# A change to a kernel

A Trainium2 kernel in raw Bass. Each change is traced through the code before it is run; then its result is given, and at the end why.

## The inputs

From the reference program:

~~~python
D_MODEL = 1024
BATCH = 1
SEQ = 256
DEPTH = 2
EPS = 1e-6
ROPE_THETA = 10000.0
D_FF = 2816
CONV_K = 4
BLOCK = 128
D_MIX = 2 * D_MODEL
SSD_WIDTH = D_MIX // 2
SSD_HEAD_DIM = 64
SSD_HEADS = SSD_WIDTH // SSD_HEAD_DIM
SSD_GROUPS = 2
SSD_STATE = 128
SSD_CONV_DIM = SSD_WIDTH + 2 * SSD_GROUPS * SSD_STATE
SSD_CHUNK = 128
ML_WIDTH = D_MIX - SSD_WIDTH
ML_HEADS = 4
ML_V_DIM = ML_WIDTH // ML_HEADS
ML_QK_DIM = ML_V_DIM // 2
ML_CHUNK = 128
HY_SPLITS = (SSD_WIDTH, SSD_CONV_DIM, SSD_HEADS, ML_HEADS * ML_QK_DIM, ML_HEADS * ML_QK_DIM,
             ML_WIDTH, ML_WIDTH, ML_HEADS, ML_HEADS)
HY_IN = sum(HY_SPLITS)
ATT_HEAD_DIM = 64
ATT_HEADS = D_MODEL // ATT_HEAD_DIM
IDX_HEADS = ATT_HEADS // 2
IDX_DIM = ATT_HEAD_DIM
TOPK_MAX = 256
SA_SPLITS = (ATT_HEADS * ATT_HEAD_DIM, ATT_HEAD_DIM, ATT_HEAD_DIM, IDX_HEADS * IDX_DIM, IDX_DIM, IDX_HEADS)
SA_IN = sum(SA_SPLITS)
N_EVEN = (DEPTH + 1) // 2
N_ODD = DEPTH // 2
GRID_W = 64
NA_HEADS = 8
NA_HEAD_DIM = 64
def setup_inputs(seed=0):
    out = dict(first_inputs(seed))
    for name, value in second_inputs(seed + 1).items():
        if name != "x":
            out[name + "_2"] = value
    return out
def setup_inputs(seed=0):
    import zlib
    import numpy as np
    out = dict(_drawn_inputs(seed))
    spreads = {}
    factors = {'hy_conv_b': 2.89,
     'hy_d_skip': 3.611,
     'hy_igate_bias': 64.0,
     'hy_mlstm_norm': 3.438,
     'sa_q_norm': 8.0,
     'sa_k_norm': 8.0,
     'na_q_norm_2': 8.0,
     'na_k_norm_2': 8.0,
     'na_rpb_2': 5.971,
     'gla_gf_up_2': 2.669,
     'gla_gf_bias_2': 22.546,
     'gla_gb_bias_2': 43.04,
     'gla_out_norm_2': 3.886,
     'mla_cq_norm_2': 8.0,
     'mla_ckv_norm_2': 8.0,
     'mla_q_norm_2': 8.0,
     'mla_k_norm_2': 8.0,
     'ffn2_norm_2': 2.696,
     'gla_gb_up_2': 8.0}
    for name, (base, spread) in spreads.items():
        noise = np.random.default_rng([zlib.crc32(name.encode()), seed]).standard_normal(out[name].shape)
        drawn = base * np.exp(spread * noise) if base else spread * noise
        out[name] = __import__('jax').numpy.asarray(drawn.astype(out[name].dtype))
    for name, factor in factors.items():
        out[name] = (out[name] * factor).astype(out[name].dtype)
    return out
~~~

## The kernel

This version passes the check below. Parts that the changes do not touch are left out, as marked.

~~~python
from contextlib import ExitStack
import concourse.bass as bass
import numpy as np
from concourse import mybir
F32 = mybir.dt.float32
F32R = mybir.dt.float32r
BF16 = mybir.dt.bfloat16
I32 = mybir.dt.int32
ALU = mybir.AluOpType
ACT = mybir.ActivationFunctionType
AX = mybir.AxisListType
P = 128
S = 256
TT = S // P
D = 1024
KD = D // P
# ... lines 17 to 21 left out
SLOTS = 4
LEAD = 3
SLOT = 2048
COLS = 256
# ... lines 26 to 60 left out
MLA_H, MLA_NOPE, MLA_R, MLA_DV = 4, 128, 64, 128
# ... lines 62 to 72 left out
N_GA, N_GB = 96, 94
# ... lines 74 to 89 left out
def constants():
# ... lines 91 to 104 left out
    half = MLA_R // 2
# ... lines 106 to 115 left out
    def __call__(self, sem, n=1):
# ... lines 117 to 132 left out
        self.see, self.banks, self.piece = Tally(), Banks(), 0
# ... lines 134 to 139 left out
def two_blocks(nc, A, out):
    with ExitStack() as ctx:
        def sb(name, shape, dt=F32, where=ctx):
            return where.enter_context(nc.sbuf_tensor(name, shape, dt))
        def sem(name):
            return ctx.enter_context(nc.semaphore(name))
        xT = sb("xT", [P, KD, S])
        hT = sb("hT", [P, 2, KD, S], F32R)
# ... lines 148 to 161 left out
        gain = sb("gain", [P, N_GA + N_GB])
# ... lines 163 to 165 left out
        zeros = sb("zeros", [P, P], BF16)
# ... lines 167 to 170 left out
        squares = sb("squares", [P, 2048])
# ... lines 172 to 181 left out
        x_tok = squares[:, :].rearrange("p (a d) -> p a d", a=TT)
        gdec = sb("gdec", [P, 2, 2, 4])
        heads4 = sb("heads4", [ML_H, 1])
        acc = ctx.enter_context(nc.psum_tensor("acc", [P, 4, 512], F32))
        bank = ctx.enter_context(nc.psum_tensor("bank", [P, 4, 512], F32))
# ... lines 187 to 193 left out
        ctx.enter_context(nc.sbuf_tensor("later_room", [P, TT * SSD_W + ML_H * S], F32))
# ... lines 195 to 231 left out
        with ExitStack() as m:
# ... lines 233 to 280 left out
            g_raw = acc[:, 2:4, :].rearrange("p d (a n) -> p d a n", a=TT)
            ke = mix[:, 0, :].rearrange("p (d a n) -> p d a n", d=2, a=TT)
            gst = soft[:, :, :, :].rearrange("p n a s -> p (n a s)").rearrange("p (d j n v) -> p d j n v", d=2, j=2, n=3)
            am = squares[:, 0:512].rearrange("p (d a n) -> p d a n", d=2, a=TT)
            glT = mix[0:16, 1, 0:512].rearrange("p (d s) -> p d s", d=2)
            gl_rows = mix[0:17, 1, 0:512].rearrange("p (d s) -> p d s", d=2)
            gqT, gkT = (squares[:, n:n + 512].rearrange("p (j s) -> p j s", j=2) for n in (1024, 1536))
            a_in = squares[:, 1024:2048].rearrange("p (h a n) -> p h a n", h=GLA_H, a=TT)
        raw_in = [sem(f"raw_in{i}") for i in range(SLOTS)]
        hi_ready, lo_ready = sem("hi_ready"), sem("lo_ready")
        flip_hi = sem("flip_hi")
        full = [sem(f"bank_full{i}") for i in range(4)]
# ... lines 293 to 298 stand in the diff
        sa_flip, sa_flipped, sa_value = sem("sa_flip_full"), sem("sa_flipped"), sem("sa_value_full")
        sa_out_hi, sa_out_lo = sem("sa_out_hi"), sem("sa_out_lo")
        sa_mask, sa_diag_made, sa_summed = sem("sa_mask_ready"), sem("sa_diag_made"), sem("sa_index_summed")
# ... lines 302 to 325 left out
        acc_full, acc_taken = sem("acc_full"), sem("acc_taken")
        x_ready, hT_hi, hT_ready = sem("x_ready"), sem("hT_hi"), sem("hT_ready")
        x_squares, sums_ready, sums_full = sem("x_squares"), sem("sums_ready"), sem("sums_full")
# ... lines 329 to 346 left out
        steps = {n: sem(f"{n}_step") for n in ("pe", "act", "dve", "pool", "sp")}
# ... lines 348 to 359 left out
        def acc_pair(b):
            return acc[:, b, :].rearrange("p (k s) -> p k s", k=2)
# ... lines 362 to 376 left out
        def load(t, src):
# ... lines 378 to 382 left out
            t.e.dma_start(dst, src).then_inc(raw_in[n % SLOTS], 16)
# ... lines 384 to 391 left out
        def split_hi(t, n):
            if n < len(PIECES):
                size = PIECES[n]
                t.e.wait_ge(raw_in[n % SLOTS], 16 * (n // SLOTS + 1))
                t.e.activation(part_hi[:, n % SLOTS, 0:size], raw[:, n % SLOTS, 0:size], ACT.Copy).then_inc(hi_ready, 1)
        def split_lo(t, n):
            if n < len(PIECES):
                size = PIECES[n]
                t.e.wait_ge(hi_ready, n + 1)
                t.e.tensor_tensor(part_lo[:, n % SLOTS, 0:size], raw[:, n % SLOTS, 0:size],
                                  part_hi[:, n % SLOTS, 0:size].bitcast(F32), ALU.subtract).then_inc(lo_ready, 1)
# ... lines 403 to 405 left out
        def next_lo(t):
            t.piece += 1
            split_lo(t, t.piece - 1 + LEAD)
        def through(t):
            return SLOTS + t.piece
        def arrived(t):
            n = t.piece
            t.piece += 1
            t.e.wait_ge(lo_ready, n + 1)
            return n % SLOTS
        def slot_cols(s, part, w=COLS):
            return parts[part][:, s, 0:KD * w].rearrange("p (k c) -> p k c", k=KD)
        def slot_rows(s, part, n=D):
            return parts[part][:, s, 0:2 * n].rearrange("p (k c) -> p k c", k=2)
        PASSES = ((0, 0), (0, 1), (1, 0))
# ... lines 421 to 428 stand in the diff
        def split_hi_opening(t, g):
            t.e.wait_ge(raw_in[0] if g else first_raw, 16)
            t.e.activation(opening_half(part_hi, g), opening_half(raw, g), ACT.Copy).then_inc(hi_ready if g else first_hi, 1)
        def split_lo_opening(t, g):
            t.e.wait_ge(hi_ready if g else first_hi, 1)
            t.e.tensor_tensor(opening_half(part_lo, g), opening_half(raw, g), opening_half(part_hi, g).bitcast(F32),
                              ALU.subtract).then_inc(lo_ready if g else first_lo, 1)
        def ffn_sync(t, wg, wu, wd):
# ... lines 437 to 440 left out
            if t.piece == 1:
                t.e.wait_ge(x_in[1], 16)
# ... lines 443 to 450 left out
        def up_banks(c, which):
            return (acc if c % 2 else bank)[:, 2 * which:2 * which + 2, :]
        def high_of(banks):
            return banks[:, :, 0:S]
        def low_of(banks):
# ... lines 456 to 465 stand in the diff
                        mm = pe.matmul(tiles[:, f, :].rearrange("p (h s) -> p h s", h=2),
                                       slot_cols(s, 0)[:, k, f * P:(f + 1) * P], hT[:, :, k, :], start=(first and k == 0),
                                       stop=(not first and k == KD - 1), skip_group_check=True)
                return mm
            def narrow(first):
                for f in range(2):
                    for k in range(KD):
                        mm = pe.matmul(tiles[:, f, 0:S], slot_cols(s, 1)[:, k, f * P:(f + 1) * P], hT[:, 0, k, :],
                                       start=(first and k == 0), stop=(not first and k == KD - 1), skip_group_check=True)
                return mm
            if narrow_first:
                narrow(True)
                mm = wide(False)
            else:
                wide(True)
                if between:
                    between()
                mm = narrow(False)
            mm.then_inc(piece_done, 1)
        def ffn_up_first(t, s, hi_k, both_k):
            pe = t.e
            def narrow(f, ks):
                for k in ks:
                    if f == 0:
                        hi_k(k)
                    pe.matmul(up_banks(0, 0)[:, f, 0:S], slot_cols(s, 1)[:, k, f * P:(f + 1) * P], hT[:, 0, k, :],
                              start=(k == 0), stop=False, skip_group_check=True)
            def both(f, ks):
                for k in ks:
                    if f == 0:
                        both_k(k)
                    mm = pe.matmul(up_banks(0, 0)[:, f, :].rearrange("p (h s) -> p h s", h=2),
                                   slot_cols(s, 0)[:, k, f * P:(f + 1) * P], hT[:, :, k, :], start=False,
                                   stop=(k == KD - 1), skip_group_check=True)
# ... lines 500 to 507 left out
                    mm = both(f, (k,))
            mm.then_inc(piece_done, 1)
        def ffn_up_opening(t, hi_k, both_k):
# ... lines 511 to 532 stand in the diff
                mm = pe.matmul(acc[:, d // 2, (d % 2) * S:(d % 2 + 1) * S], rows_hl(w)[:, d * P:(d + 1) * P], moving(g),
                               start=(first and d % 2 == 0 and g + w == 0), stop=(last and g == 1),
                               skip_group_check=True)
            return mm
        def ffn_down(t, b, s, k0, k1, split_end):
            pe = t.e
            tiles = down_banks(b)
            narrow_first = (3 * b + k0 // 8) % 2 == 0
            def wide(f, first):
                for k in range(k0, k1):
                    mm = pe.matmul(tiles[:, f, :].rearrange("p (h s) -> p h s", h=2),
                                   slot_cols(s, 0)[:, k - k0, f * P:(f + 1) * P], ff[:, :, k, :], start=(first and k == 0),
                                   stop=(not first and k == FF_K - 1), skip_group_check=True)
                return mm
            def narrow(f, first):
                for k in range(k0, k1):
                    mm = pe.matmul(tiles[:, f, 0:S], slot_cols(s, 1)[:, k - k0, f * P:(f + 1) * P], ff[:, 0, k, :],
                                   start=(first and k == 0), stop=(not first and k == FF_K - 1), skip_group_check=True)
# ... lines 551 to 556 left out
            elif narrow_first:
# ... lines 558 to 567 left out
        def ffn_tensor(t, k):
            pe = t.e
            all_taken(t)
            if k == 0:
# ... lines 572 to 581 stand in the diff
                    if c == 1 and which == 1:
                        pe.wait_ge(up_out, done + 1)
                        if k == 0:
                            flip_gains_tensor(t)
                        root_row_tensor(t, bank[:, 3, :])
                    if c > 1:
                        pe.wait_ge(up_out if which else gate_out, done + c - 1)
                    if c == 2 and which == 1:
                        pe.wait_ge(root_row_ready, t.roots)
                    ffn_up(t, c, s, which)
            last_of_acc, last_of_bank = done + CHUNKS - 1, done + CHUNKS
            room = ((gate_out, last_of_acc), (gate_out, last_of_bank), (up_out, last_of_bank), (up_out, last_of_acc))
            for b in range(4):
                for j, (k0, k1) in enumerate(DOWN_KS):
                    s = arrived(t)
# ... lines 597 to 604 left out
        def out_flip_tensor(t, b):
            pe = t.e
            for k in range(2):
                if b == 3 and k == 0:
                    pe.wait_ge(first_ready, 8)
                else:
                    pe.wait_ge(x_ready, 4 * STAGES + b + 1)
# ... lines 612 to 616 left out
        def ffn_scalar(t, k):
            act = t.e
            p = t.piece
            for c in range(CHUNKS):
                n = CHUNKS * k + c
                v = silu_gate[:, c % 2, :]
                act.wait_ge(piece_done, SLOTS + p + 2 * c + 1)
# ... lines 624 to 627 left out
                act.activation(low_rows[:, 0, :, :], low_of(up_banks(c, 0)), ACT.Copy).then_inc(gate_low, 1)
# ... lines 629 to 632 left out
                act.wait_ge(piece_done, SLOTS + p + 2 * c + 2)
                if c:
                    act.wait_ge(up_out, n)
                act.activation(low_rows[:, 1, :, :], low_of(up_banks(c, 1)), ACT.Copy).then_inc(up_low, 1)
# ... lines 637 to 651 left out
        def ffn_down_scalar(t, at):
            act = t.e
            def high(k):
                act.activation(hT[:, 0, k, :], xT[:, k, :], ACT.Copy, scale=gain[:, at + k:at + k + 1]).then_inc(hT_hi, 1)
            def low_out(f0, f1):
                act.activation(down_rows[:, f0:f1, :], low_of(down_banks(b))[:, f0:f1, :], ACT.Copy).then_inc(down_low, 1)
            for b in range(4):
# ... lines 659 to 662 left out
                if b < 3:
                    act.wait_ge(piece_done, SLOTS + t.piece + 1)
                    low_out(0, 2)
                    next_hi(t)
                    act.wait_ge(x_ready, t.see(x_ready))
# ... lines 668 to 670 left out
                else:
                    act.wait_ge(first_ready, t.see(first_ready))
                    if at is not None:
                        high(2 * b)
                    act.wait_ge(x_ready, t.see(x_ready))
                    if at is not None:
                        high(2 * b + 1)
                if at is not None:
                    act.activation(square_rows[:, b, :, :], xT[:, 2 * b:2 * b + 2, :], ACT.Square).then_inc(x_squares, 1)
            next_hi(t)
            if at is None:
                x_out_scalar(t, 3)
        def x_out_scalar(t, b):
            for n, w in ((0, P), (1, P)) if b == 3 else ((0, S),):
                c = b * S + n * P
                t.e.wait_ge(out_full, b + 1 + n)
                t.e.activation(x_tok[:, :, c:c + w], down_banks(b)[:, n, 0:TT * w].rearrange("p (a c) -> p a c", a=TT),
                               ACT.Copy).then_inc(x_token, 1)
        def ffn_vector(t, k):
            dve = t.e
            p = t.piece
            for c in range(CHUNKS):
                n = CHUNKS * k + c
                v = silu_gate[:, c % 2, :].rearrange("p (f s) -> p f s", f=2)
# ... lines 695 to 701 stand in the diff
                    dve.wait_ge(gate_out, n + 1)
                    dve.tensor_tensor(v, v, root_rows(2), ALU.mult).then_inc(gate_scaled, 1)
                    next_lo(t)
# ... lines 705 to 710 stand in the diff
                    dve.wait_ge(gate_out, n + 1)
                    dve.tensor_tensor(v, v, root_rows(2), ALU.mult).then_inc(gate_scaled, 1)
                dve.wait_ge(up_out, n + 1)
# ... lines 714 to 720 left out
                dve.tensor_tensor(ff[:, 1, 2 * c:2 * c + 2, :], v, ff[:, 0, 2 * c:2 * c + 2, :].bitcast(F32), ALU.subtract)\
# ... lines 722 to 724 left out
        def ffn_down_vector(t, at):
            dve = t.e
            def added(k0, k1, sig):
                v, f0, f1 = xT[:, k0:k1, :], k0 % 2, k0 % 2 + k1 - k0
# ... lines 729 to 740 left out
            def low(k):
                dve.wait_ge(hT_hi, t.see(hT_hi))
                dve.scalar_tensor_tensor(hT[:, 1, k, :], xT[:, k, :], gain[:, at + k:at + k + 1],
                                         hT[:, 0, k, :].bitcast(F32), ALU.mult, ALU.subtract).then_inc(hT_ready, 1)
            for b in range(4):
                next_lo(t)
                next_lo(t)
                if b < 3:
                    dve.wait_ge(piece_done, SLOTS + t.piece + 1)
# ... lines 750 to 754 left out
                else:
# ... lines 756 to 759 left out
                    dve.wait_ge(piece_done, SLOTS + t.piece + 1)
# ... lines 761 to 763 left out
                if at is not None:
                    dve.wait_ge(x_squares, t.see(x_squares))
# ... lines 766 to 768 left out
            if at is not None:
                dve.tensor_tensor(sums[:, :], squares[:, 0:S], squares[:, S:2 * S], ALU.add).then_inc(sums_ready, 1)
            next_lo(t)
        def acc_is_free(t):
            t.e.wait_ge(acc_taken, 4 * t.acc_uses)
            t.e.wait_ge(root_row_ready, t.roots)
            t.acc_uses += 1
        def hT_waits(t):
            n, m = t.see(hT_ready, KD) - KD, t.see(hT_hi, KD) - KD
            return lambda k: t.e.wait_ge(hT_hi, m + k + 1), lambda k: t.e.wait_ge(hT_ready, n + k + 1)
        def root_col_tensor(t, out):
            pe = t.e
            pe.wait_ge(sums_ready, t.see(sums_ready))
            for a in range(TT):
                mm = pe.matmul(out[:, a:a + 1], sums[:, a * P:(a + 1) * P], one_col[:, :], start=True, stop=True)
            mm.then_inc(sums_full, 1)
# ... lines 785 to 792 left out
        def pre_scalar(t, at):
            act = t.e
            for b in range(4):
                act.wait_ge(x_ready, t.see(x_ready))
                for k in (2 * b, 2 * b + 1):
                    act.activation(hT[:, 0, k, :], xT[:, k, :], ACT.Copy, scale=gain[:, at + k:at + k + 1])\
                        .then_inc(hT_hi, 1)
            act.activation(squares[:, :], xT[:, :, :].rearrange("p k s -> p (k s)"), ACT.Square).then_inc(x_squares, 1)
            if t.piece:
                next_hi(t)
        def root_row_scalar(t):
            act = t.e
            act.wait_ge(root_row_full, t.see(root_row_full))
            act.activation(root_row[:, :], acc[:, 1, 0:S], ACT.Copy).then_inc(root_row_ready, 1)
            act.wait_ge(root_row_ready, t.see(root_row_ready))
        def acc_filled(t, b, all_told=False):
            if b < 3 or all_told:
                t.e.wait_ge(acc_full, t.see(acc_full))
            else:
                t.e.wait_ge(piece_done, SLOTS + t.piece + 2)
        def add_vector(t, b, scale):
            dve = t.e
            acc_filled(t, b, scale is None)
            v = xT[:, 2 * b:2 * b + 2, :]
            if scale is None:
                ins = dve.tensor_copy(v, acc_pair(b))
            else:
                ins = dve.scalar_tensor_tensor(v, acc_pair(b), scale, v, ALU.mult, ALU.add)
            ins.then_inc(x_ready, 1)
            dve.wait_ge(x_ready, t.see(x_ready))
            dve.sem_inc(acc_taken, 1)
            t.see(acc_taken)
        def pre_vector(t, at, scale):
# ... lines 826 to 828 left out
            def low(b):
                dve.wait_ge(hT_hi, t.see(hT_hi, 2))
                for k in (2 * b, 2 * b + 1):
                    dve.scalar_tensor_tensor(hT[:, 1, k, :], xT[:, k, :], gain[:, at + k:at + k + 1],
                                             hT[:, 0, k, :].bitcast(F32), ALU.mult, ALU.subtract).then_inc(hT_ready, 1)
# ... lines 834 to 841 left out
        def sums_vector(t):
            dve = t.e
            dve.wait_ge(x_squares, t.see(x_squares))
            for n in (1024, 512):
                t.link(dve.tensor_tensor(squares[:, 0:n], squares[:, 0:n], squares[:, n:2 * n], ALU.add))
            dve.tensor_tensor(sums[:, :], squares[:, 0:S], squares[:, S:2 * S], ALU.add).then_inc(sums_ready, 1)
        def root_col_vector(t, out):
            dve = t.e
            dve.wait_ge(sums_full, t.see(sums_full))
            t.link(dve.tensor_copy(stat[:, 0, 0:TT], out[:, 0:TT]))
            y, w = root_vector(t, stat[:, 0, 0:TT], D, last_factor=True)
            dve.tensor_tensor(root_col[:, :], y, w, ALU.mult).then_inc(root_col_ready, 1)
        def rms_scalar(t, src, n, d):
# ... lines 855 to 861 left out
            act.activation(sq, src, ACT.Square).then_inc(squares_ready, 1)
# ... lines 863 to 885 left out
        def squares_wanted(t):
            t.e.sem_inc(norm_src, 1)
# ... lines 888 to 919 left out
        def flip_out(t, dst, n, scale, rows_out, mine):
            for k0 in range(0, n, 2):
# ... lines 922 to 925 left out
                ks = range(k0, min(k0 + 2, n))
# ... lines 927 to 938 left out
        def flip_scalar(t, dst, n, scale=None, rows_out=P):
# ... lines 940 to 946 left out
        def flip_alone_vector(t, n):
            t.e.sem_inc(flip_src, 1)
            for k0 in range(0, n, 2):
                t.banks.take()
        def flip_vector(t, dst, n, scale=None, rows_out=P):
            t.e.sem_inc(flip_src, 1)
# ... lines 953 to 955 left out
        def split_flip_scalar(t, dst, n, scale=None):
# ... lines 957 to 964 left out
        def split_flip_vector(t, dst, n, scale=None, signal=True):
            if signal:
                t.e.sem_inc(flip_src, 1)
# ... lines 968 to 1035 left out
        def pair_scalar(t, pair, dst, done, func=ACT.Copy, scale=root_col):
            for a in range(TT):
                if a == 0:
                    t.e.wait_ge(full[pair[0]], t.banks.filled[pair[0]])
                else:
                    t.e.wait_ge(piece_done, SLOTS + done)
# ... lines 1042 to 1059 left out
        def project_rows_vector(t, dsts, scale=1.0):
# ... lines 1061 to 1067 left out
        def down_tensor(t, actT, n, hT_k=None):
            pe = t.e
            acc_is_free(t)
            for k0 in range(0, n, 2):
                s = arrived(t)
                for d in range(KD):
# ... lines 1074 to 1078 left out
                    if k0 == n - 2 and d in (1, 3, 5):
                        mm.then_inc(acc_full, 1)
# ... lines 1081 to 1109 left out
        def out_piece(t, actT, k0, first=False, last=False):
            pe = t.e
            s = arrived(t)
            for d in range(KD):
# ... lines 1114 to 1116 left out
                if last and d in (1, 3, 5):
                    mm.then_inc(acc_full, 1)
            mm.then_inc(piece_done, 1)
        def hybrid_tensor(t):
# ... lines 1121 to 1125 left out
            hi_k, low_k = hT_waits(t)
# ... lines 1127 to 1183 left out
            def spread(n, h):
# ... lines 1185 to 1188 left out
                pe.matmul(bank_of(b).rearrange("p (k n) -> p k n", k=4), hy_ident[:, :], masks, start=False, stop=True,
                          skip_group_check=True).then_inc(full[b], 1)
# ... lines 1191 to 1318 left out
        def hybrid_scalar(t):
# ... lines 1320 to 1345 left out
            def v_out(dst):
                b = t.banks.take(by_piece=True)
                act.wait_ge(piece_done, SLOTS + t.piece + 1)
# ... lines 1349 to 1459 left out
        def hybrid_vector(t):
# ... lines 1461 to 1475 left out
            def xbc_out(i, b, piece):
                dve.wait_ge(piece_done, SLOTS + piece)
# ... lines 1478 to 1480 left out
                dve.sem_inc(hy_rows_in, 1)
# ... lines 1482 to 1544 left out
            dve.sem_inc(hy_decay_in, 1)
# ... lines 1546 to 1660 left out
            dve.sem_inc(hy_roots, 1)
# ... lines 1662 to 1725 left out
        def out_row_first(t):
            pe = t.e
            s = t.piece % SLOTS
            pe.wait_ge(hi_ready, t.piece + 1)
# ... lines 1730 to 1743 left out
        def out_rows_tail(t):
# ... lines 1745 to 1747 left out
            for d, k in order:
# ... lines 1749 to 1751 left out
                if k == 7 and d in (1, 3, 5):
                    mm.then_inc(acc_full, 1)
            mm.then_inc(piece_done, 1)
        def sparse_tensor(t):
# ... lines 1756 to 1775 left out
            pe.wait_ge(acc_taken, 4 * t.acc_uses)
# ... lines 1777 to 1876 left out
        def flip_scaled_scalar(t, dst, n, scale=1.0):
# ... lines 1878 to 1884 left out
        def sparse_scalar(t):
# ... lines 1886 to 1890 left out
            def out_of(j, b=None):
# ... lines 1892 to 1894 left out
                act.wait_ge(piece_done, SLOTS + n0 + j + 1)
# ... lines 1896 to 1913 left out
            act.activation(squares[:, 1024:1024 + TT * 64].rearrange("p (a d) -> p a d", a=TT), sa[:, :, SA_K:SA_K + 64],
                           ACT.Square).then_inc(squares_ready, 1)
# ... lines 1916 to 1934 left out
            def root_of(half):
                v, w = stat[:, 1, 16 * half:16 * half + 16], stat[:, 3, 16 * half:16 * half + 16]
                act.wait_ge(sa_mean, half + 1)
                t.link(act.activation(w, v, ACT.Ln))
                t.link(act.activation(v, w, ACT.Exp, scale=-0.5))
                act.activation(stat[:, 2, 16 * half:16 * half + 16], v, ACT.Copy, scale=-1.0).then_inc(sa_root, 1)
# ... lines 1941 to 1967 left out
            for j in range(1, SA_H // 2 + 2):
# ... lines 1969 to 1978 left out
                if j > 1:
                    act.wait_ge(sa_value, j - 1)
                    act.activation(hT[:, 0, j - 2, :], bank[:, value_bank, 0:S], ACT.Copy).then_inc(sa_out_hi, 1)
# ... lines 1982 to 1993 left out
        def sparse_vector(t):
# ... lines 1995 to 2032 left out
            dve.sem_inc(flip_src, 2)
# ... lines 2034 to 2047 left out
            dve.sem_inc(flip_src, 1)
# ... lines 2049 to 2061 left out
            dve.sem_inc(flip_src, 2)
# ... lines 2063 to 2066 left out
            dve.sem_inc(norm_src, 1)
# ... lines 2068 to 2118 left out
            for j in range(SA_H // 2 + 2):
# ... lines 2120 to 2125 left out
                if j > 1:
                    dve.wait_ge(sa_out_hi, j - 1)
                    dve.tensor_tensor(hT[:, 1, j - 2, :], bank[:, value_bank, 0:S], hT[:, 0, j - 2, :].bitcast(F32),
                                      ALU.subtract).then_inc(sa_out_lo, 1)
# ... lines 2130 to 2185 left out
        def branch_tensor(t, k0, second_half=None):
# ... lines 2187 to 2190 left out
            for a in range(TT):
# ... lines 2192 to 2199 left out
                if k0 and a == 0:
                    mm.then_inc(acc_full, 1)
            mm.then_inc(piece_done, 1)
        def branch_halves_tensor(t, k0):
# ... lines 2204 to 2207 left out
            for n in range(2):
# ... lines 2209 to 2214 left out
                if k0 and n == 0:
                    mm.then_inc(acc_full, 1)
            mm.then_inc(piece_done, 1)
        def combine(t, n, parts=(0, 1)):
            dve = t.e
            for a in parts:
                if a == 0:
                    dve.wait_ge(acc_full, t.see(acc_full))
# ... lines 2223 to 2230 left out
            dve.sem_inc(acc_taken, 4)
            t.see(acc_taken, 4)
            dve.sem_inc(gt_free, 1)
        def combine_half(t, n):
            dve = t.e
            if n == 0:
                dve.wait_ge(acc_full, t.see(acc_full))
# ... lines 2238 to 2243 left out
            dve.sem_inc(acc_taken, 2)
# ... lines 2245 to 2251 left out
        def na_tensor(t, l, pair):
# ... lines 2253 to 2284 left out
            for i in range(NA_H + 3):
# ... lines 2286 to 2296 left out
                if i >= 4 and i % 2 == 0:
# ... lines 2298 to 2301 left out
                    for st in range(TT):
                        for h in (h0, h0 + 1):
                            r = lo(h)
                            mm = pe.matmul(acc[r:r + 64, 3, 0:S], z[:, st, Z_NV + h * 64:Z_NV + (h + 1) * 64],
                                           soft_pT[:, h % 2, st * S:(st + 1) * S], start=(st == 0), stop=(st == TT - 1),
                                           skip_group_check=True)
# ... lines 2308 to 2324 left out
        def na_scalar(t, l, pair):
# ... lines 2326 to 2358 left out
            for i in range(NA_H + 3):
# ... lines 2360 to 2363 left out
                if i >= 4 and i % 2 == 0:
                    n = i // 2 - 2
                    act.wait_ge(na_value, pairs + n + 1)
                    act.activation(brT[:, 0, n, :], acc[:, 3, 0:S], ACT.Copy).then_inc(na_hi, 1)
                h = i - 2
                if 0 <= h < NA_H:
                    act.wait_ge(na_flip, base + h + 1)
                    act.activation(soft_pT[:, h % 2, :], acc[:, 2, :], ACT.Copy).then_inc(na_flipped, 1)
# ... lines 2372 to 2421 left out
        def grow(t):
# ... lines 2423 to 2434 left out
            dve.sem_inc(gla_qk, 1)
# ... lines 2436 to 2512 left out
        def gla_vector(t, l):
# ... lines 2514 to 2516 left out
            for d in range(2):
# ... lines 2518 to 2534 left out
                dve.sem_inc(taken[of_half[1 - c % 2]], 1)
# ... lines 2536 to 2542 left out
            dve.sem_inc(gla_state, 1)
# ... lines 2544 to 2704 left out
        def triple_tensor(t, l):
# ... lines 2706 to 2708 left out
            hi_k, low_k = hT_waits(t)
# ... lines 2710 to 2732 left out
            pe.wait_ge(acc_taken, 4 * t.acc_uses)
# ... lines 2734 to 2801 left out
            pe.wait_ge(acc_taken, 4 * t.acc_uses - 2)
# ... lines 2803 to 2811 left out
            pe.wait_ge(acc_taken, 4 * t.acc_uses)
# ... lines 2813 to 2818 left out
            for k0 in range(2, KD, 2):
                s = arrived(t)
                for d in range(KD):
# ... lines 2822 to 2825 left out
                    if k0 == KD - 2 and d in (1, 3, 5):
                        mm.then_inc(acc_full, 1)
                mm.then_inc(piece_done, 1)
        def triple_scalar(t, l):
# ... lines 2830 to 2834 left out
            for j, b in enumerate(first):
# ... lines 2836 to 2838 left out
                else:
                    act.wait_ge(piece_done, SLOTS + t.piece + 1)
# ... lines 2841 to 2923 left out
            for k0 in range(0, KD, 2):
# ... lines 2925 to 2927 left out
                act.activation(hT[:, 0, k0:k0 + 2, :], halves(b), ACT.Copy, scale=0.5).then_inc(mix_hi, 1)
# ... lines 2929 to 2932 left out
        def triple_vector(t, l):
# ... lines 2934 to 2945 left out
            dve.sem_inc(c_roots, 1)
# ... lines 2947 to 2973 left out
            dve.sem_inc(norm_src, 1)
# ... lines 2975 to 3017 left out
            dve.sem_inc(na_src, 1)
# ... lines 3019 to 3039 left out
            for k0 in range(0, KD, 2):
# ... lines 3041 to 3045 left out
                dve.scalar_tensor_tensor(hT[:, 1, k0:k0 + 2, :], halves(b), 0.5, hT[:, 0, k0:k0 + 2, :].bitcast(F32),
                                         ALU.mult, ALU.subtract).then_inc(taken[b], 1)
# ... lines 3048 to 3069 left out
        def setup_vector(t):
# ... lines 3071 to 3073 left out
            dve.tensor_tensor(w_gates_s[:, 1, :, :], w_gates[:, :, :], w_gates_s[:, 0, :, :].bitcast(F32), ALU.subtract)
# ... lines 3075 to 3084 left out
            t.link(dve.tensor_scalar(n, n, magic, None, ALU.subtract))
# ... lines 3086 to 3093 left out
            t.link(dve.tensor_scalar(rope_t[:, 0:2, :], rope_t[:, 0:2, :], pi_in, -pi_in, ALU.min, ALU.max))
            dve.sem_inc(to_act, 1)
        block = ctx.enter_context(nc.Block())
# ... lines 3097 to 3105 stand in the diff
                ffn_sync(t, *FFNS[2 * n + 1][:3])
            for n, (c, w) in enumerate(((0, S), (S, S), (2 * S, S), (3 * S, P), (3 * S + P, P))):
                sp.wait_ge(x_token, n + 1)
                sp.dma_start(out[0].rearrange("(a p) d -> p a d", p=P)[:, :, c:c + w],
                             x_tok[:, :, c:c + w]).then_inc(out_done, 16)
            sp.wait_ge(out_done, 80)
# ... lines 3112 to 3132 left out
        for v in (A["na_q_norm_2"], A["na_k_norm_2"]):
            for half in range(2):
                small(gain_rows[at:at + DEPTH, 1, half * 64:(half + 1) * 64], v)
# ... lines 3136 to 3151 left out
        def _(act):
            t = Thread(act, steps["act"])
            act.dma_start(ident, A["constants"][:, 0:P]).then_inc(ident_in, 16)
            act.dma_start(*first_gain).then_inc(first_gain_in, 16)
            b = filled(t)
# ... lines 3157 to 3169 stand in the diff
                ffn_down_scalar(t, MIXERS[n][0])
                MIXERS[n][3](t, *MIXERS[n][5])
                pre_scalar(t, FFNS[2 * n + 1][3])
# ... lines 3173 to 3175 left out
        def _(pool):
# ... lines 3177 to 3184 left out
            pool.wait_ge(piece_done, SLOTS + len(FFN_PIECES) + len(MIXER_PIECES[0]) - 7)
# ... lines 3186 to 3202 left out
            for at in (0, 4):
                half = slice(at, at + 4)
# ... lines 3205 to 3211 left out
                t.done(pool.tensor_tensor(halves_of[1][:, :, half, :], turned[2][:, :, half, :], turned[3][:, :, half, :],
                                          ALU.add), sa_late_turned)
            win = late(C_WIN, GRID_W)
            for l in range(DEPTH):
# ... lines 3216 to 3219 left out
                for a in range(TT):
                    for half in range(2):
                        for r in range(ROWS):
                            row = r - (2 * a + half) + WIN_R - 1
# ... lines 3224 to 3226 left out
                            dst = na_bias[half * 64:(half + 1) * 64, :, a, r * GRID_W:(r + 1) * GRID_W]
                            pool.wait_ge(piece_done, pieces_through(l + 1) + 5 + (2 * a + half) * ROWS + r)
# ... lines 3229 to 3232 left out
                    v = na_bias[:, h, :, :].rearrange("p a (r c) -> p (a r) c", c=GRID_W)
                    t.link(pool.tensor_tensor(v, v, win.unsqueeze(1).to_broadcast([P, TT * ROWS, GRID_W]), ALU.add))
                pool.sem_inc(bias_ready, 1)
# ... lines 3236 to 3268 stand in the diff
                ffn_vector(t, 2 * n)
                if n == 0:
                    dve.wait_ge(to_dve, t.see(to_dve))
                ffn_down_vector(t, MIXERS[n][0])
                MIXERS[n][4](t, *MIXERS[n][5])
                if n in (1, 2):
                    dve.sem_inc(bias_room, 1)
                pre_vector(t, FFNS[2 * n + 1][3], 1.0)
                ffn_vector(t, 2 * n + 1)
                ffn_down_vector(t, None if n == 3 else FFNS[2 * n + 2][3])
        @block.tensor
        def _(pe):
# ... lines 3281 to 3286 stand in the diff
                if c % 2 == 0:
                    pe.wait_ge(x_in[c // 2], 16)
                if c == 1:
# ... lines 3290 to 3292 left out
                        .then_inc(full[b], 1)
                for k in (2 * c, 2 * c + 1):
                    for a in range(TT):
# ... lines 3296 to 3301 stand in the diff
                MIXERS[n][2](t, *MIXERS[n][5])
                ffn_tensor(t, 2 * n + 1)
            out_flip_tensor(t, 3)
# ... lines 3305 to 3311 left out
def kernel(**inputs):
# ... lines 3313 to 3322 left out
    out = nc.dram_tensor("out_x", (1, S, D), F32, kind="ExternalOutput").ap()
# ... lines 3324 to 3326 left out
~~~

## The check

Each version is built for the chip and then run in the instruction-level simulator with its race detector on. The run must end, and the outputs must be finite and agree with the reference within bounds. A version can fail by a data race, a semaphore race, a deadlock, NaN or inf, wrong values, a read of memory that it has not written, or a refusal by the build. The simulator fills memory that was never written with NaN and refuses most reads of bytes that still belong to an earlier tile.

## Change 1, to the kernel above

~~~diff
--- before.py
+++ after.py
@@ -293,6 +293,7 @@
         taken = [sem(f"bank_taken{i}") for i in range(4)]
         piece_done = sem("piece_done")
         first_raw, first_hi, first_lo = sem("first_raw"), sem("first_hi"), sem("first_lo")
+        zeros_made, x_late, x_first_squares = sem("zeros_made"), sem("x_late_copied"), sem("x_first_squares")
         ident_in, first_gain_in, small_in, later_in, gains_in = sem("ident_in"), sem("first_gain_in"), sem("small_in"), sem("later_in"), sem("gains_in")
         x_in = [sem(f"x_in{i}") for i in range(2)]
         sa_score, sa_max, sa_exp, sa_norm = sem("sa_score_full"), sem("sa_max_ready"), sem("sa_exp_ready"), sem("sa_norm_ready")
@@ -421,8 +422,11 @@
         def opening_half(v, g):
             return v[:, 0, g * KD * COLS // 2:(g + 1) * KD * COLS // 2]
         def load_opening(t, w):
-            t.e.wait_ge(piece_done, 1)
             for g, landed in ((0, first_raw), (1, raw_in[0])):
+                c = slice(g * D // 2, (g + 1) * D // 2)
+                t.e.dma_start(x_tok[:, :, c], A["x"][0].rearrange("(a p) d -> p a d", p=P)[:, :, c]).then_inc(x_in[g], 16)
+                if g == 0:
+                    t.e.wait_ge(piece_done, 1)
                 t.e.dma_start(opening_half(raw, g).rearrange("p (k c) -> p k c", k=KD // 2),
                               cols_of(w, 0)[:, g * KD // 2:(g + 1) * KD // 2, :]).then_inc(landed, 16)
             t.piece += 1
@@ -456,10 +460,11 @@
             return banks[:, :, S:2 * S]
         def down_banks(b):
             return (acc, bank, bank, acc)[b][:, (0, 0, 2, 2)[b]:(2, 2, 4, 4)[b], :]
-        def ffn_up(t, c, s, which, between=None):
+        def ffn_up(t, c, s, which, between=None, narrow_first=None):
             pe = t.e
             tiles = up_banks(c, which)
-            narrow_first = which == 0
+            if narrow_first is None:
+                narrow_first = which == 0
             def wide(first):
                 for f in range(2):
                     for k in range(KD):
@@ -511,22 +516,22 @@
             pe = t.e
             for g in range(2):
                 ks = range(g * KD // 2, (g + 1) * KD // 2)
+                pe.wait_ge(hi_ready if g else first_hi, 1)
+                for k in ks:
+                    hi_k(k)
+                    both_k(k)
+                    for f in range(2):
+                        pe.matmul(up_banks(0, 0)[:, f, :].rearrange("p (h s) -> p h s", h=2),
+                                  slot_cols(0, 0)[:, k, f * P:(f + 1) * P], hT[:, :, k, :], start=(k == 0),
+                                  stop=False, skip_group_check=True)
                 if g == 0:
                     pe.wait_ge(first_lo, 1)
                 else:
                     arrived(t)
                 for f in range(2):
                     for k in ks:
-                        if f == 0:
-                            hi_k(k)
-                        pe.matmul(up_banks(0, 0)[:, f, 0:S], slot_cols(0, 1)[:, k, f * P:(f + 1) * P], hT[:, 0, k, :],
-                                  start=(k == 0), stop=False, skip_group_check=True)
-                for k in ks:
-                    both_k(k)
-                    for f in range(2):
-                        mm = pe.matmul(up_banks(0, 0)[:, f, :].rearrange("p (h s) -> p h s", h=2),
-                                       slot_cols(0, 0)[:, k, f * P:(f + 1) * P], hT[:, :, k, :], start=False,
-                                       stop=(k == KD - 1), skip_group_check=True)
+                        mm = pe.matmul(up_banks(0, 0)[:, f, 0:S], slot_cols(0, 1)[:, k, f * P:(f + 1) * P], hT[:, 0, k, :],
+                                       start=False, stop=(k == KD - 1), skip_group_check=True)
             mm.then_inc(piece_done, 1)
         def down_tile(pe, rows_hl, moving, d, first, last, passes=PASSES):
             for g, w in passes:
@@ -572,10 +577,20 @@
                 ffn_up_opening(t, *hT_waits(t))
             else:
                 ffn_up_first(t, arrived(t), *hT_waits(t))
-            ffn_up(t, 0, arrived(t), 1, between=lambda: root_col_tensor(t, acc[:, 3, :]))
+            if k == 0:
+                pe.wait_ge(hi_ready, 2)
+                ffn_up(t, 0, t.piece % SLOTS, 1, between=lambda: arrived(t))
+                root_col_tensor(t, acc[:, 3, :])
+            else:
+                ffn_up(t, 0, arrived(t), 1, between=lambda: root_col_tensor(t, acc[:, 3, :]))
             done = CHUNKS * k
             for c in range(1, CHUNKS):
                 for which in range(2):
+                    if k == 0 and c == 1 and which == 0:
+                        pe.wait_ge(acc_taken, 4 * t.acc_uses)
+                        pe.wait_ge(hi_ready, 3)
+                        ffn_up(t, c, t.piece % SLOTS, which, between=lambda: arrived(t), narrow_first=False)
+                        continue
                     s = arrived(t)
                     if c == 1 and which == 0:
                         pe.wait_ge(acc_taken, 4 * t.acc_uses)
@@ -695,7 +710,9 @@
                 dve.wait_ge(piece_done, SLOTS + p + 2 * c + 1)
                 dve.wait_ge(gate_low, n + 1)
                 dve.tensor_tensor(v, high_of(up_banks(c, 0)), low_rows[:, 0, :, :], ALU.add).then_inc(gate_out, 1)
-                if c == 0:
+                if n == 0:
+                    pass
+                elif c == 0:
                     next_lo(t)
                     root_col_vector(t, acc[:, 3, :])
                 else:
@@ -705,6 +722,9 @@
                 dve.wait_ge(piece_done, SLOTS + p + 2 * c + 2)
                 dve.wait_ge(up_low, n + 1)
                 dve.tensor_tensor(up_rows, high_of(up_banks(c, 1)), low_rows[:, 1, :, :], ALU.add).then_inc(up_out, 1)
+                if n == 0:
+                    root_col_vector(t, acc[:, 3, :])
+                    next_lo(t)
                 if c == 0:
                     next_lo(t)
                     dve.wait_ge(root_row_ready, t.see(root_row_ready))
@@ -3097,9 +3117,6 @@
         @block.sync
         def _(sp):
             t = Thread(sp, steps["sp"])
-            for half in range(2):
-                c = slice(half * 512, (half + 1) * 512)
-                sp.dma_start(x_tok[:, :, c], A["x"][0].rearrange("(a p) d -> p a d", p=P)[:, :, c]).then_inc(x_in[half], 16)
             for n in range(4):
                 ffn_sync(t, *FFNS[2 * n][:3])
                 MIXERS[n][1](t, *MIXERS[n][5])
@@ -3157,13 +3174,20 @@
             act.activation(gain[:, 0:N_GF], bank[:, b, 0:N_GF], ACT.Copy).then_inc(taken[b], 1)
             act.wait_ge(taken[b], t.banks.uses[b])
             for b in range(4):
-                act.wait_ge(x_ready, t.see(x_ready))
+                act.wait_ge(acc_full, b + 1)
                 for k in (2 * b, 2 * b + 1):
-                    act.activation(hT[:, 0, k, :], xT[:, k, :], ACT.Copy, scale=gain[:, k:k + 1]).then_inc(hT_hi, 1)
-                if b in (1, 2):
-                    split_hi_opening(t, b - 1)
+                    act.activation(hT[:, 0, k, :], acc_pair(b)[:, k % 2, :], ACT.Copy, scale=gain[:, k:k + 1])\
+                        .then_inc(hT_hi, 1)
+                if b % 2:
+                    split_hi_opening(t, b // 2)
+            act.wait_ge(hT_ready, KD // 2)
+            act.activation(squares[:, 0:1024], acc[:, 0:2, :].rearrange("p b n -> p (b n)"), ACT.Square).then_inc(x_first_squares, 1)
             split_hi(t, 1)
-            act.activation(squares[:, :], xT[:, :, :].rearrange("p k s -> p (k s)"), ACT.Square).then_inc(x_squares, 1)
+            act.wait_ge(hT_ready, KD)
+            act.activation(squares[:, 1024:2048], acc[:, 2:4, :].rearrange("p b n -> p (b n)"), ACT.Square).then_inc(x_squares, 1)
+            act.activation(xT[:, 4:8, :].rearrange("p k s -> p (k s)"), acc[:, 2:4, :].rearrange("p b n -> p (b n)"), ACT.Copy)\
+                .then_inc(x_late, 1)
+            t.see(x_ready, 4)
             split_hi(t, 2)
             for n in range(4):
                 ffn_scalar(t, 2 * n)
@@ -3236,33 +3260,33 @@
         @block.vector
         def _(dve):
             t = Thread(dve, steps["dve"])
-            dve.memset(zeros[:, :], 0.0)
+            dve.memset(zeros[:, :], 0.0).then_inc(zeros_made, 1)
             dve.memset(one_col[:, :], 1.0)
             dve.memset(w_gates[:, :, :], 0.0)
             dve.memset(gate_bias[:, :], 0.0)
             t.done(dve.memset(ones[:, :], 1.0), setup_v)
             dve.memset(hrow[:, :, :], 0.0)
             dve.memset(mv[:, :, :, ML_V:ML_VA], 1.0)
-            add_vector(t, 0, None)
-            add_vector(t, 1, None)
             t.banks.take()
             all_taken(t)
             def low_part(k):
                 if k % 2 == 0:
                     dve.wait_ge(hT_hi, t.see(hT_hi, 2))
-                dve.scalar_tensor_tensor(hT[:, 1, k, :], xT[:, k, :], gain[:, k:k + 1], hT[:, 0, k, :].bitcast(F32),
-                                         ALU.mult, ALU.subtract).then_inc(hT_ready, 1)
-            low_part(0)
-            low_part(1)
-            add_vector(t, 2, None)
-            add_vector(t, 3, None)
-            split_lo_opening(t, 0)
-            low_part(2)
-            low_part(3)
-            split_lo_opening(t, 1)
-            for k in range(4, KD):
-                low_part(k)
+                dve.scalar_tensor_tensor(hT[:, 1, k, :], acc_pair(k // 2)[:, k % 2, :], gain[:, k:k + 1],
+                                         hT[:, 0, k, :].bitcast(F32), ALU.mult, ALU.subtract).then_inc(hT_ready, 1)
+            for g in range(2):
+                for k in range(g * KD // 2, (g + 1) * KD // 2):
+                    low_part(k)
+                split_lo_opening(t, g)
+            dve.wait_ge(x_first_squares, 1)
+            add_vector(t, 0, None)
+            add_vector(t, 1, None)
             split_lo(t, 1)
+            dve.wait_ge(x_late, 1)
+            dve.sem_inc(x_ready, 2)
+            dve.sem_inc(acc_taken, 2)
+            for counted in (acc_full, acc_taken, x_ready):
+                t.see(counted, 2)
             sums_vector(t)
             split_lo(t, 2)
             for n in range(4):
@@ -3281,6 +3305,11 @@
             t = Thread(pe, steps["pe"])
             t.acc_uses = t.roots = 0
             pe.sem_inc(piece_done, SLOTS)
+            def turn_over(n):
+                for _ in range(n):
+                    pe.matmul(bank[:, 3, 0:P], zeros[:, :], zeros[:, :], start=True, stop=True)
+            pe.wait_ge(zeros_made, 1)
+            turn_over(40)
             pe.wait_ge(setup_v, 1)
             pe.wait_ge(ident_in, 16)
             for c in range(4):
@@ -3296,6 +3325,8 @@
                         mm = pe.transpose(acc[:, c, (k % 2) * S + a * P:(k % 2) * S + (a + 1) * P],
                                           x_tok[:, a, k * P:(k + 1) * P], ident)
                 mm.then_inc(acc_full, 1)
+                if c % 2:
+                    turn_over(16 if c == 1 else 8)
             t.acc_uses = 1
             for n in range(4):
                 ffn_tensor(t, 2 * n)
~~~

### Trace

1. Hunks in order.
 - H1: three new semaphores, `zeros_made`, `x_late`, `x_first_squares`.
 - H2: `load_opening` issues the two `x_tok` DMAs (`x_in[g]`), with the `piece_done` wait after the first.
 - H3: `ffn_up` gains the argument `narrow_first`.
 - H4: `ffn_up_opening` does the wide pass before the narrow one, in `bank` banks 0 and 1.
 - H5: in `ffn_tensor` at k == 0, pieces 1 and 2 start on `hi_ready`, and `root_col_tensor` (acc bank 3) follows piece 1.
 - H6/H7: at n == 0 the vector engine does `root_col_vector` after `up_out`, then `next_lo`.
 - H8: the old x DMAs are removed.
 - H9: ACT reads `acc` directly, writes `squares` in halves and copies `xT[:, 4:8]`.
 - H10: DVE reads `acc` for the low parts, and copies only pairs 0 and 1 into `xT`.
 - H11/H12: zero matmuls into `bank[:, 3, 0:P]`.

2. H2 and H8. x half 0 goes to x_tok columns 0:512 and half 1 to 512:1024. PE waits `x_in[c // 2]` at c = 0 and 2; c = 0, 1 transpose k = 0..3, which are columns 0:512, and c = 2, 3 use the rest. Each `x_in` receives one 16. The wait on `piece_done` >= 1 is met by `pe.sem_inc(piece_done, SLOTS)`, which precedes every PE wait. Weights land in `raw` slot 0, first on `first_raw`, then on `raw_in[0]`, as before. `ffn_sync` still waits `x_in[1]` at piece 1, after its issue. No cycle.

3. H9: do the squares overwrite x_tok while PE still reads it? `x_tok = squares[:, :]`, so squares[:, 0:1024] is token block a = 0 for all of D, including k = 4..7. The wait `hT_ready` >= 4 alone covers only c = 0 and 1. However, ACT has already passed `act.wait_ge(acc_full, b + 1)` with b = 3, so `acc_full` is 4 and the last transpose has completed; the skill page on TensorE says matmuls start and complete in program order. That wait closes it for both halves.

4. PSUM collisions on acc. For b = 0, ACT waits `acc_full` 1 and reads bank 0 while PE writes bank 1. DVE `low_part(0)` waits hT_hi 2, when both ACT reads of bank 0 are over. For k = 2 it waits 4, for k = 6 it waits 8. ACT's square over banks 0:2 waits hT_ready 4, so DVE has finished both; DVE then touches only banks 2 and 3. DVE's `add_vector(0)` and `(1)` read banks 0 and 1 after `x_first_squares`, while ACT's next PSUM reads, banks 2:4, wait hT_ready 8. DVE leaves those banks alone until it has waited for `x_late`. No overlap in one bank, which the Trainium skill's PSUM page would treat as an error even for two reads.

5. Operand legality. `low_part` takes one PSUM tensor, an SBUF pointer scalar and SBUF `hT`, so a single PSUM tensor input. ACT reads 1024 fp32 across two banks, within the ScalarE limit of 4K free elements in PSUM. `xT[:, 4:8]` is 4·256 = 1024 elements, matching acc[:, 2:4]; acc_pair order (k s) agrees with the flattening. The fp32 copy keeps the values of the old DVE copy.

6. Counters. DVE: two `add_vector` calls give acc_full, x_ready and acc_taken 2 seen each; `sem_inc(x_ready, 2)` and `sem_inc(acc_taken, 2)` bring 4, and `t.see(counted, 2)` accounts for them. ACT formerly saw x_ready four times and now does `t.see(x_ready, 4)`. These increments come after `wait_ge(x_late, 1)`, so ACT's last acc read and the xT write are complete. Could a sequencer increment run ahead of DVE's own low_part reads? x_late depends on hT_ready 8, attached to those reads, so no. x_squares is incremented once and seen once in `sums_vector`; the first half is covered by `x_first_squares`.

7. H4. For g = 0, PE waits first_hi, then hT counts per k, and the wide matmul at k = 0 has start=True on each of two separate banks, clearing each over all 512 columns. Narrow adds into columns 0:256 with start=False after `first_lo`. For g = 1, wide waits hi_ready 1, and narrow waits lo_ready 1 through `arrived`, making piece 1. The last narrow matmul is k = 7 with stop=True and carries piece_done. All three products remain. ACT makes first_hi after b = 1 and hi_ready 1 after b = 3, both before needing hT_ready, so no cycle forms.

8. H5. hi_ready is 1 after the opening, 2 after `split_hi(1)`, 3 after `split_hi(2)`. Piece 1 uses slot 1; which = 1 gives wide first, then `arrived` waits lo_ready 2. `root_col_tensor` writes acc bank 3: is ACT still copying it? sums_ready follows DVE's waits for x_late and x_squares, so no. Then c = 1, which = 0 uses slot 2, waits acc_taken 4 and hi_ready 3, and writes acc[:, 0:2]; between gives lo_ready 3, and `continue` avoids a second pass. The next `arrived` is piece 3, slot 3, lo_ready 4.

9. H6/H7: up_out 1 formerly followed the read of acc bank 3 and now precedes it. May PE's c = 1, which = 1 (acc[:, 2:4]) overwrite the root sums? PE first executes `arrived` for piece 3, needing lo_ready 4. DVE's `next_lo` for piece 3 comes after `root_col_vector`, whose bank read is a linked `tensor_copy`. That order protects the bank independently of the unprinted body of `root_row_tensor`.

10. Deadlock around that move. DVE's up_out 1 needs piece 1 and up_low; root_col needs sums_full, which PE gives straight after piece 1. PE's piece 2 needs lo_ready 3, produced before `ffn_vector`. Piece 3's hi split is in ACT's left-out lines; formerly DVE needed it before up_out 1 and before root_col, so it cannot depend on either. The number of `next_lo` calls at c = 0 stays two, pieces 3 and 4.

11. One side effect: piece_done for piece 1 now precedes PE's read of `sums`, so ACT may write low_rows[:, 1] meanwhile. The layouts of low_rows and up_rows are left out; no printed line overlays them on `sums`.

12. H11/H12. zeros is [128, 128] BF16, written by the memset that carries `zeros_made`; PE waits for it. bank 3 columns 0:128 are written only by PE here and read by no one; `ffn_up(0, which=1)` later restarts banks 2 and 3 with start=True. The gain flip lands in a bank chosen by `Banks().take()`, whose body is left out; nothing printed puts that first take at bank 3. The semaphore total with three more cannot be formed.

13. Weighing: the riskiest new access is the later read of acc bank 3 after up_out; lo_ready 4 behind the linked copy closes it. The x_tok alias is closed by acc_full 4. What remains is confined to unseen layouts, so the forecast is that the check passes.

Verdict before the run: it passes the check (chance of passing: 84 in 100).

### Result

The version passed the check. It also gave the right result on a Trainium2 chip.

## Why change 1 passed

A near version failed with a data race:

~~~text
PsumBankConflict: PSUM bank conflict (core 0): Activation READ(acc) and the earlier DVE READ(acc) both use PSUM bank 0, partitions 0-31, and nothing orders them: the earlier instruction is DVE instruction #9 and engine Activation is only synchronized with DVE instructions through #5.
[cut]
~~~

From that version to this one:

~~~diff
--- before.py
+++ after.py
@@ -294,5 +294,5 @@
         piece_done = sem("piece_done")
         first_raw, first_hi, first_lo = sem("first_raw"), sem("first_hi"), sem("first_lo")
-        zeros_made, x_late = sem("zeros_made"), sem("x_late_copied")
+        zeros_made, x_late, x_first_squares = sem("zeros_made"), sem("x_late_copied"), sem("x_first_squares")
         ident_in, first_gain_in, small_in, later_in, gains_in = sem("ident_in"), sem("first_gain_in"), sem("small_in"), sem("later_in"), sem("gains_in")
         x_in = [sem(f"x_in{i}") for i in range(2)]
@@ -3181,6 +3181,8 @@
                 if b % 2:
                     split_hi_opening(t, b // 2)
-            act.activation(squares[:, 0:1024], acc[:, 0:2, :].rearrange("p b n -> p (b n)"), ACT.Square)
+            act.wait_ge(hT_ready, KD // 2)
+            act.activation(squares[:, 0:1024], acc[:, 0:2, :].rearrange("p b n -> p (b n)"), ACT.Square).then_inc(x_first_squares, 1)
             split_hi(t, 1)
+            act.wait_ge(hT_ready, KD)
             act.activation(squares[:, 1024:2048], acc[:, 2:4, :].rearrange("p b n -> p (b n)"), ACT.Square).then_inc(x_squares, 1)
             act.activation(xT[:, 4:8, :].rearrange("p k s -> p (k s)"), acc[:, 2:4, :].rearrange("p b n -> p (b n)"), ACT.Copy)\
@@ -3277,4 +3279,5 @@
                     low_part(k)
                 split_lo_opening(t, g)
+            dve.wait_ge(x_first_squares, 1)
             add_vector(t, 0, None)
             add_vector(t, 1, None)
~~~

The riskiest place is `acc` banks 0 and 1, which two engines now read straight from PSUM: ACT for the high parts and squares, DVE for `low_part` and `add_vector`. The PSUM page states the deciding rule, and the message agrees: unordered accesses by two engines to one bank and quadrant conflict, reads against reads included.

In the near version ACT issued `act.activation(squares[:, 0:1024], acc[:, 0:2, :]` with no wait on DVE. The message's pair is ACT reading `acc` bank 0 against earlier DVE #9. Counting from 1, the seven memsets are #1 to #7 and #5 is the `ones` memset that signals `setup_v`; #9 is then likely `low_part(1)`, the second `low_part` read of bank 0.

`act.wait_ge(hT_ready, KD // 2)` prevents exactly this: four increments mean `low_part` 0 to 3 have finished with banks 0 and 1. `act.wait_ge(hT_ready, KD)` does the same for banks 2 and 3. In the other direction `dve.wait_ge(x_first_squares, 1)` holds `add_vector` off banks 0 and 1 until the square has read them. Versions lacking only one of these latter two waits are not run. Previously ACT read `xT` in SBUF, so these ACT reads of `acc` did not exist.

The trace in hindsight. The forecast was right. Step 4 decided it: it takes the `hT_ready` 4, `x_first_squares` and `hT_ready` 8 waits in turn, and the near run shows that an unordered ACT read of bank 0 is really refused. Step 11 rested on the left-out layouts of `low_rows` and `up_rows`, step 12 on the left-out body of `Banks().take()`, and step 10 partly on ACT's left-out lines. The pass settles those doubts for the simulator, along with the semaphore total; the separate chip run gave the right result.

To carry over. When a change lets two engines read a PSUM bank directly instead of an SBUF copy, list every pair of accesses per bank, reads included, and find a completion wait for each pair in whichever order they come.
